# A change to a kernel

A Trainium2 kernel in Tile. Each change is traced through the code before it is run; then its result is given, and at the end why.

## The inputs

From the reference program:

~~~python
D_MODEL = 1024
BATCH = 1
SEQ = 512
DEPTH = 1
CHUNK = 64
N_HEADS = 16
N_KV_HEADS = 4
HEAD_DIM = 64
WINDOW = 128
WINDOW_CHUNKS = WINDOW // CHUNK
N_BUCKETS = 32
MAX_DISTANCE = 128
LRU_WIDTH = D_MODEL
LRU_BLOCKS = 16
LRU_BLOCK = LRU_WIDTH // LRU_BLOCKS
CONV_WIDTH = 4
LRU_C = 8.0
D_FF = 2816
RMS_EPS = 1e-6
Q_W = N_HEADS * HEAD_DIM
KV_W = N_KV_HEADS * HEAD_DIM
IN_W = Q_W + 2 * KV_W + 2 * LRU_WIDTH
N_BRANCHES = 2
NEG_INF = -1e30
kernel_name = "hybrid_rglru_swa_sink_macaron"
_drawn_inputs = setup_inputs
def setup_inputs(seed: int = 0) -> dict:
    key = jax.random.key(seed)
    ks = jax.random.split(key, 32)
    f32 = jnp.float32
    L, D = DEPTH, D_MODEL
    def nrm(k, shape, scale):
        return jax.random.normal(k, shape, f32) * scale
    def gain(k):
        return 1.0 + 0.05 * jax.random.normal(k, (L, D), f32)
    a0 = jax.random.uniform(ks[10], (L, LRU_WIDTH), f32, 0.9, 0.999)
    return {
        "x": jax.random.normal(ks[0], (BATCH, SEQ, D), f32),
        "ffn1_pre_g": gain(ks[1]),
        "ffn1_w1": nrm(ks[2], (L, D, D_FF), D ** -0.5),
        "ffn1_w3": nrm(ks[3], (L, D, D_FF), D ** -0.5),
        "ffn1_w2": nrm(ks[4], (L, D_FF, D), D_FF ** -0.5),
        "ffn1_post_g": gain(ks[5]),
        "mix_pre_g": gain(ks[6]),
        "w_in": nrm(ks[7], (L, D, IN_W), D ** -0.5),
        "conv_w": nrm(ks[8], (L, CONV_WIDTH, LRU_WIDTH), CONV_WIDTH ** -0.5),
        "conv_b": nrm(ks[9], (L, LRU_WIDTH), 0.02),
        "rg_a_w": nrm(ks[11], (L, LRU_BLOCKS, LRU_BLOCK, LRU_BLOCK), LRU_BLOCK ** -0.5),
        "rg_a_b": nrm(ks[12], (L, LRU_WIDTH), 0.1),
        "rg_x_w": nrm(ks[13], (L, LRU_BLOCKS, LRU_BLOCK, LRU_BLOCK), LRU_BLOCK ** -0.5),
        "rg_x_b": nrm(ks[14], (L, LRU_WIDTH), 0.1),
        "lru_lambda": jnp.log(a0) - jnp.log1p(-a0),
        "w_lru_out": nrm(ks[15], (L, LRU_WIDTH, D), LRU_WIDTH ** -0.5),
        "attn_sinks": nrm(ks[16], (L, N_HEADS), 0.5),
        "rel_bias": nrm(ks[17], (N_BUCKETS, N_HEADS), 0.5),
        "w_attn_out": nrm(ks[18], (L, Q_W, D), Q_W ** -0.5),
        "w_gate": nrm(ks[19], (L, D, N_BRANCHES * D), D ** -0.5),
        "b_gate": nrm(ks[20], (L, N_BRANCHES * D), 0.1),
        "w_o": nrm(ks[21], (L, D, D), D ** -0.5),
        "mix_post_g": gain(ks[22]),
        "ffn2_pre_g": gain(ks[23]),
        "ffn2_w1": nrm(ks[24], (L, D, D_FF), D ** -0.5),
        "ffn2_w3": nrm(ks[25], (L, D, D_FF), D ** -0.5),
        "ffn2_w2": nrm(ks[26], (L, D_FF, D), D_FF ** -0.5),
        "ffn2_post_g": gain(ks[27]),
    }
def setup_inputs(seed=0):
    import zlib
    import numpy as np
    out = dict(_drawn_inputs(seed))
    spreads = {}
    factors = {'rg_a_b': 3.773, 'attn_sinks': 8.0, 'ffn2_post_g': 3.935}
    for name, (base, spread) in spreads.items():
        noise = np.random.default_rng([zlib.crc32(name.encode()), seed]).standard_normal(out[name].shape)
        drawn = base * np.exp(spread * noise) if base else spread * noise
        out[name] = __import__('jax').numpy.asarray(drawn.astype(out[name].dtype))
    for name, factor in factors.items():
        out[name] = (out[name] * factor).astype(out[name].dtype)
    return out
~~~

## The kernel

This version passes the check below. Parts that the changes do not touch are left out, as marked.

~~~python
from contextlib import ExitStack
import numpy as np
import concourse.bass as bass
import concourse.tile as tile
from concourse import mybir
from concourse._compat import with_exitstack
from concourse.masks import make_identity
F32 = mybir.dt.float32
F32R = mybir.dt.float32r
AF = mybir.ActivationFunctionType
ALU = mybir.AluOpType
P = 128
SEQ = 512
D = 1024
KT = D // P
D_FF = 2816
FT = D_FF // P
NT = SEQ // P
N_HEADS = 16
N_KV = 4
# ... lines 21 to 40 left out
def hybrid_layer(ctx: ExitStack, tc: tile.TileContext, a: dict, out: bass.AP):
    nc = tc.nc
    act, dve, pool, pe, sp = nc.scalar, nc.vector, nc.gpsimd, nc.tensor, nc.sync
    cp = ctx.enter_context(tc.tile_pool(name="cp", bufs=1))
    sb = ctx.enter_context(tc.tile_pool(name="sb", bufs=NSLOT))
# ... lines 46 to 48 left out
    def slot(shape, dt=F32, name="s"):
        uid[0] += 1
        return sb.tile(shape, dt, tag="slot", name=f"{name}_{uid[0]}")
    def bank(name="ps"):
        uid[0] += 1
        return pp.tile([P, 512], F32, tag="ps", name=f"{name}_{uid[0]}")
    def small(w, name="m", bufs=4):
        uid[0] += 1
        return sm.tile([P, w], F32, tag=f"sm{w}", name=f"{name}_{uid[0]}", bufs={1: 11, 4: 12}.get(w, bufs))
    def f32(ap):
        return ap.bitcast(F32)
    ident = cp.tile([P, P], F32, name="ident")
    vec = cp.tile([P, V_N], F32, name="vec")
    chalf = cp.tile([P, KT], F32, name="chalf")
    cneg = cp.tile([P, KT], F32, name="cneg")
    bhalf = cp.tile([P, 4 * KT + 8], F32, name="bhalf")
    cp.tile([P, 192], F32, name="gap")
    uT = cp.tile([P, 2, KT, SEQ], F32R, name="uT")
    order = []
    def want(name, n):
# ... lines 69 to 74 stand in the diff
        for i in range(n, FT, 2):
# ... lines 76 to 83 stand in the diff
    order += [("xr", i) for i in range(8)]
    order += [("wg", i) for i in range(8)]
    order += [("wk", 0), ("wk", 1), ("wv", 0), ("wv", 1)]
    order += [("wq", 0), ("wq", 1)]
    order += [("xg", i) for i in range(8)]
    att_units = [("lru", 0), ("lru", 1), ("wq", 2), ("wq", 3), ("lru", 2), ("lru", 3), ("wq", 4), ("wq", 5)]
    att_units += [("lru", 4), ("lru", 5), ("lru", 6), ("wq", 6), ("wq", 7), ("lru", 7)]
    att_units += [("wg", i) for i in range(8, 16)]
    order += att_units
    order += [("wao", i) for i in range(8)]
    want("wo", 8)
    want_ffn("w1b", "w3b", NC2)
# ... lines 96 to 102 stand in the diff
            raws[k] = slot([P, D], name=f"raw_{nm}{i}")
            if k in apart:
                n = apart[k]
                src = a[nm][(i - n) * P : (i - n + 2) * P, n * 512 : n * 512 + 512]
                sp.dma_start(out=raws[k].rearrange("p (b c) -> p b c", b=2), in_=src.rearrange("(b p) c -> p b c", p=P))
            else:
                sp.dma_start(out=raws[k], in_=a[nm][i * P : (i + 1) * P, :])
            loaded.add(k)
    def dma_to(n):
        while st["dma"] < min(n, len(order)):
            dma_one(st["dma"])
            st["dma"] += 1
    def split_to(n):
        while st["split"] < min(n, len(order)) and st["split"] not in paired:
            k = st["split"]
            if k in apart:
                st["split"] += 1
                continue
            dma_to(k + 1)
            r = raws.pop(k)
            hi = slot([P, D], F32R, name="whi")
            lo = slot([P, D], F32R, name="wlo")
            act.activation(hi, r, AF.Copy)
            dve.tensor_tensor(out=lo, in0=r, in1=f32(hi), op=ALU.subtract)
            pairs[k] = (hi, lo)
            st["split"] += 1
    def get(nm, i, ahead=2, rawahead=3):
        k = st["get"]
        assert order[k] == (nm, i), (order[k], nm, i)
        dma_to(k + 1 + ahead)
        split_to(k + 1 + ahead)
        dma_to(st["split"] + rawahead)
        st["get"] += 1
        return pairs.pop(k)
    due = []
    now = [0]
    def later(n, fn, rank=1):
        uid[0] += 1
        due.append((now[0] + n, rank, uid[0], fn))
    def point(flush=False):
        now[0] += 1
        while True:
            first = min((d[0] for d in due), default=None)
            if first is None or (first > now[0] and not flush):
                return
            item = min(d for d in due if d[0] == first) if flush else min((d for d in due if d[0] <= now[0]), key=lambda d: d[1:])
            due.remove(item)
            item[3]()
# ... lines 151 to 153 left out
    def mm_feat(ps, w, c0=0, c1=SEQ, xh=None, xl=None):
        wh, wl = w
# ... lines 156 to 169 left out
    def mm_tok(acc, x, t, w, first, last, ns=(0, 1)):
        wh, wl = w
        c = slice(t * P, (t + 1) * P)
        for n in ns:
            s = slice(n * 512, (n + 1) * 512)
            pe.matmul(acc[n], x[:, 0, c], wh[:, s], start=first, stop=False, skip_group_check=True)
            pe.matmul(acc[n], x[:, 0, c], wl[:, s], start=False, stop=False, skip_group_check=True)
            pe.matmul(acc[n], x[:, 1, c], wh[:, s], start=False, stop=last, skip_group_check=True)
    def rstd_of(ssq, scale=1.0, during=lambda: None):
        n = ssq.shape[-1]
        v, s, r, e, r2 = (small(n, x) for x in ("v", "s", "r", "e", "r2"))
# ... lines 181 to 192 left out
    def bcast(name):
        t = slot([P, D], name=f"bc_{name}")
        src = a[name]
        pool.dma_start(out=t, in_=bass.AP(tensor=src.tensor, offset=src.offset, ap=[[0, P], [1, D]]))
        return t
    def post_norm(acc, res, gpost, scale, dst, after=None):
# ... lines 199 to 221 left out
        sp.dma_start(out=keep[t], in_=res)
# ... lines 223 to 237 left out
    def transpose_out(banks, t, xf=None):
        c = slice(t * P, (t + 1) * P)
        for half, ps in enumerate(banks):
            ks = slice(half * 4, half * 4 + 4)
# ... lines 242 to 250 left out
    def tok_gemm(nm, xs, n, R, gpost_name, scale, gpre_name, first, h_src, h_dst, x_to=None, xf=None):
        F = n - R
        acc = {}
# ... lines 254 to 258 left out
        pre = min(2, F)
# ... lines 260 to 279 left out
    def tok_finish(nm, xs, n, F, acc, w, gpost_name, scale, gpre_name, first, h_src, h_dst, x_to, xf):
# ... lines 281 to 298 left out
        for t in range(NT):
# ... lines 300 to 302 left out
            if not gpre_name:
                o = slot([P, D], name="o")
                def store(nn, c, t=t, o=o):
                    sp.dma_start(out=out[t * P : (t + 1) * P, c], in_=o[:, c])
                post_norm(acc[t], res.pop(t), gpost, scale, o, store)
# ... lines 308 to 315 left out
            us[t] = norms(acc[t], t, res.pop(t), gpost, scale, gpre, h_dst)
# ... lines 317 to 325 left out
        for i, key in enumerate(first):
            ws.append(get(*key, ahead=len(first) - 1 - i, rawahead=2))
            bs.append(bank("f"))
            mm_feat(bs[i], ws[i], 0, 256)
            if i == 0:
                tr = transpose_mm(us[t - 1])
                us[t] = norms(acc[t], t, res.pop(t), gpost, scale, gpre, h_dst)
                transpose_out(tr, t - 1, xf)
        transpose_out(transpose_mm(us[t]), t, xf)
        get_ahead()
# ... lines 336 to 398 stand in the diff
                hi, lo, src = pend.pop(0)
                dve.tensor_tensor(out=lo, in0=src, in1=f32(hi), op=ALU.subtract)
        def hi_part(p, src):
# ... lines 402 to 442 stand in the diff
            cur = min(cur, due_ - W2_LEAD) - cost / W2_FILL
            if fn:
                todo.append((cur, due_, fn, k))
        for at_, due_, fn, k in reversed(todo):
# ... lines 447 to 457 stand in the diff
            for t in tt:
                if t not in acc:
# ... lines 460 to 540 stand in the diff
            w[k] = take(k)
            for t in range(NT):
                mm_tok(acc[t], hid[k], t, w[k], False, False)
                if t % 2:
                    point()
        keep_ = keep
        point(True)
        keep_.clear()
        return tok_finish(nm, hid, FT, F, acc, w, gpost_name, scale, gpre_name, first, h_src, h_dst, None, None)
# ... lines 550 to 570 stand in the diff
                    self.f[self.done] = None
                    self.done += 1
                    continue
                hT = slot([P, 2, SEQ], F32R, name="hT")
                split2(hT[:, 0, :], hT[:, 1, :], self.f[self.done])
                self.f[self.done] = None
                self.t[self.done] = hT
# ... lines 578 to 580 left out
    QH = 4 * P
    def mm_s(wa, x, ps, more=False):
        wh, wl = wa
        for k in range(4):
            s = slice(k * P, (k + 1) * P)
            xh, xl = x(0, k), x(1, k)
            first = k == 0 and not more
            pe.matmul(ps, wh[:, s], xh, start=first, stop=False, skip_group_check=True)
            pe.matmul(ps, wl[:, s], xh, start=False, stop=False, skip_group_check=True)
            pe.matmul(ps, wh[:, s], xl, start=False, stop=k == 3, skip_group_check=True)
        point()
    class Pairs:
        def __init__(self, na, nb, f0, X, hid):
            self.jobs = [(nm, f) for f in range(f0, FT, 2) for nm in (na, nb)]
            self.na, self.X, self.hid = na, X, hid
            self.k0 = order.index((na, f0))
            self.w, self.c1 = {}, {}
        def raws(self, m):
            k = self.k0 + 2 * len(self.jobs)
            dma_to(min(self.k0 + 2 * m + 2, k) + max(0, m + 1 - len(self.jobs)))
        def prep(self, m, i):
# ... lines 602 to 609 left out
            W = self.w[m]
            (ra, rb), (s12, s34) = W["r"], W["s"]
            a11, a12, a21, a22 = ra[:, :QH], ra[:, QH:], rb[:, :QH], rb[:, QH:]
            def both(src, w=2 * QH):
                hi = slot([P, w], F32R, name="whi")
                lo = slot([P, w], F32R, name="wlo")
# ... lines 616 to 636 left out
        def run(self, tail, hooks={}):
            X = self.X
            assert st["get"] == st["split"] == self.k0, (st, self.k0)
            st["get"] = st["split"] = self.k0 + 2 * len(self.jobs)
            last = lambda: None
            for n, (nm, f) in enumerate(self.jobs):
                W = self.w.pop(n)
                first = nm == self.na
# ... lines 645 to 690 left out
                def last(W=W, bu=bu, c=c, f=f, first=first):
# ... lines 692 to 710 left out
    def load_w(u, kp):
        nm, i = order[u]
        c = slice(kp * 2 * P, (kp + 1) * 2 * P)
        sp.dma_start(out=raw3[u][:, c], in_=a[nm][i * P : (i + 1) * P, c])
# ... lines 715 to 717 left out
    for _ in range(WARM):
        pe.matmul(psw, warm[:, :P], warm, start=True, stop=True)
    load_x(0, act)
    sp.dma_start(out=vec, in_=a["vec"])
    for kp in range(KT // 2):
# ... lines 723 to 731 left out
        sp.dma_start(out=xs[t], in_=x_t[t])
    hid, X1 = Hidden("w2a"), {}
# ... lines 734 to 746 left out
    def split_first(u, kp):
        c = slice(kp * 2 * P, (kp + 1) * 2 * P)
        hi, lo = pair3[u]
        split2(hi[:, c], lo[:, c], raw3[u][:, c])
    for k in range(KT):
# ... lines 752 to 760 left out
        s_ = slice(k * P, (k + 1) * P)
        for (hi, lo), p_ in zip(pair3, ps):
# ... lines 763 to 783 left out
    p1 = unit("w1a", 2)
# ... lines 785 to 798 left out
    hid.f += [silu_mul(ps[0], ps[1], Rb), silu_mul(ps[2], ps[3], Rb)]
    for i, at_ in ((3, P0A), (4, P0B)):
        later(at_, lambda i=i: pairs_a.prep(0, i))
    def softplus(at0, at1):
        lam = vec[:, V_LAM : V_LAM + KT]
        z = [small(KT, "z", 5) for _ in range(5)]
# ... lines 805 to 807 left out
        steps = []
        def tt(o, x, y):
            steps.append(lambda: dve.tensor_tensor(out=o, in0=x, in1=y, op=ALU.mult))
        def ts(o, x, s1, s2, op0, op1=None):
            kw = {"op1": op1} if op1 else {}
            steps.append(lambda: dve.tensor_scalar(out=o, in0=x, scalar1=s1, scalar2=s2, op0=op0, **kw))
        ts(z[2], z[1], 2.0, None, ALU.add)
        steps.append(lambda: dve.reciprocal(z[2], z[2]))
        tt(z[1], z[1], z[2])
        tt(z[2], z[1], z[1])
        ts(z[3], z[2], 1.0 / 17, 1.0 / 15, ALU.mult, ALU.add)
        for c in (13, 11, 9, 7, 5, 3, 1):
            tt(z[3], z[3], z[2])
            ts(z[3], z[3], 1.0 / c, None, ALU.add)
        tt(z[3], z[3], z[1])
        ts(z[4], lam, -1.0, 0.0, ALU.mult, ALU.max)
        steps.append(lambda: dve.scalar_tensor_tensor(out=z[3], in0=z[3], scalar=2.0, in1=z[4], op0=ALU.mult, op1=ALU.add))
        ts(chalf, z[3], 2.0, None, ALU.mult)
        ts(cneg, z[3], -4.0, None, ALU.mult)
        ts(bhalf, vec[:, V_BA : V_BG + 16], 0.5, None, ALU.mult)
        later(at0, heads)
        for i, step in enumerate(steps):
            later(at1 + i, step, 4)
# ... lines 831 to 837 stand in the diff
    def pair_view(p):
        return lambda e, k: p[e][:, k, :]
    def sums(xf):
        t = [slot([P, 4, 256], name="T") for _ in range(4)]
        dve.tensor_tensor(out=t[0], in0=xf[0, 1], in1=xf[0, 0], op=ALU.subtract)
        dve.tensor_tensor(out=t[2], in0=xf[1, 1], in1=xf[0, 1], op=ALU.subtract)
        dve.tensor_tensor(out=t[1], in0=xf[1, 1], in1=t[0], op=ALU.subtract)
        dve.tensor_tensor(out=t[3], in0=xf[1, 0], in1=t[1], op=ALU.subtract)
        return t
    def to_slots(src):
        p = slot([P, 4, 256], F32R, name="Xh"), slot([P, 4, 256], F32R, name="Xl")
        split2(p[0], p[1], src)
        return pair_view(p)
    def to_uT(src, hh, th):
        v = [uT[:, e, 4 * hh : 4 * hh + 4, th * 256 : th * 256 + 256] for e in range(2)]
        split2(v[0], v[1], src)
        return uview(hh, th)
    xn, tn = {(hh, th): slot([P, 4, 256], name="xn") for hh in range(2) for th in range(2)}, []
    def norm_x(k):
        for th in range(2):
            c = slice(th * 256, th * 256 + 256)
# ... lines 859 to 863 left out
    later(6, lambda: xts.clear())
    later(6, lambda: tn.extend(sums(xn)))
    later(7, lambda: X1.update(b11=to_slots(xn[0, 0])))
    later(9, lambda: X1.update(t1=to_slots(tn[0])))
    later(11, lambda: X1.update(t2=to_slots(tn[1])))
# ... lines 869 to 887 left out
    hid = None
    def rg_load():
# ... lines 890 to 894 left out
        hi = slot([P, KT, P], F32R, name="rghi")
        lo = slot([P, KT, P], F32R, name="rglo")
# ... lines 897 to 901 left out
    def hcol(base, i, r=slice(0, P)):
# ... lines 903 to 908 left out
        for sh in (1, 2, 3):
# ... lines 910 to 912 left out
    def rg_gates(i):
# ... lines 914 to 919 left out
        def products():
            ps = bank("r"), bank("i")
            lo_, hi_ = slice(0, 64), slice(64, P)
            for w_, x_ in ((0, 0), (1, 0), (0, 1)):
                for p_, r in zip(ps, (lo_, hi_)):
                    pe.matmul(p_, rgw[w_][r, i, :], xs[r, x_, :], start=w_ == x_ == 0, stop=x_ == 1)
            def gates():
                for o, p_, src, base in ((lo_, ps[0], lo_, V_BA), (hi_, ps[1], hi_, V_BA), (lo_, ps[0], hi_, V_BX), (hi_, ps[1], lo_, V_BX)):
                    act.activation((t if base == V_BA else ig)[o, :], p_[src, :], AF.Tanh, scale=0.5, bias=hcol(base, i, o))
                dve.scalar_tensor_tensor(out=ig, in0=ig, scalar=1.0, in1=xc, op0=ALU.add, op1=ALU.mult)
            later(1, gates, 2)
        later(RG_LAG, products)
    def rg_decay(i):
# ... lines 933 to 936 left out
        def factors():
            dve.scalar_tensor_tensor(out=ig, in0=e, scalar=1.0, in1=ig, op0=ALU.add, op1=ALU.mult)
            dve.scalar_tensor_tensor(out=e, in0=e, scalar=1.0, in1=t, op0=ALU.add, op1=ALU.mult)
            dve.tensor_scalar(out=e, in0=e, scalar1=-1.0, scalar2=1.0, op0=ALU.mult, op1=ALU.add)
        later(1, factors, 3)
    def rg_scan(i):
        s0, s1 = lru[i]
        t, ig, a_ = s0[:, 1, :], s1[:, 0, :], s1[:, 1, :]
        act.activation(t, t, AF.Sqrt, scale=0.25)
        def scan():
            dve.tensor_tensor(out=ig, in0=t, in1=ig, op=ALU.mult)
            dve.tensor_tensor_scan(t, a_, ig, 0.0, op0=ALU.mult, op1=ALU.add)
# ... lines 949 to 954 stand in the diff
        later(p, lambda i=i: rg_gates(i))
    for i in range(8):
        later(DECAY_AT[i], lambda i=i: rg_decay(i), 3)
        later(SCAN_AT[i], lambda i=i: rg_scan(i), 3)
    xr_ps = dict(enumerate(bs))
    for i in range(4, 8):
        xr_ps[i] = unit("xr", i)
    gz = {}
    def gate_out(i, ps):
        if i % 2 == 0:
            gz[i // 2] = slot([P, 2, SEQ], name="g")
        act.activation(gz[i // 2][:, i % 2, :], ps, AF.Tanh, scale=0.5, bias=hcol(V_BG, i))
    for i in range(8):
        ps = unit("wg", i)
        later(1, lambda i=i, ps=ps: gate_out(i, ps))
    KS = {}
    def k_out(i, ps):
        ks = {r0: slot([P, 2, SEQ], F32R, name="KS") for r0 in (0, 64)}
        for r0, k_ in ks.items():
            act.activation(k_[0:64, 0, :], ps[r0 : r0 + 64, :], AF.Copy)
            act.activation(k_[64:128, 0, :], ps[r0 : r0 + 64, :], AF.Copy)
        for r0, k_ in ks.items():
            dve.tensor_tensor(out=k_[r0 : r0 + 64, 1, :], in0=ps[r0 : r0 + 64, :], in1=f32(k_[r0 : r0 + 64, 0, :]), op=ALU.subtract)
        for r0, k_ in ks.items():
            o0 = 64 - r0
            act.activation(k_[o0 : o0 + 64, 1, :], f32(k_[r0 : r0 + 64, 1, :]), AF.Copy)
            KS[2 * i + r0 // 64] = k_
    for i in range(2):
        ps = unit("wk", i)
        later(1, lambda i=i, ps=ps: k_out(i, ps))
    wv = [get("wv", i) for i in range(2)]
# ... lines 986 to 989 left out
    for t in range(NT):
        ps = bank("v")
        c = slice(t * P, (t + 1) * P)
        o = ps[:, :256]
        for k in range(KT):
            wh, wl = wv[k // 4]
            s = slice((k % 4) * 256, (k % 4 + 1) * 256)
            pe.matmul(o, uT[:, 0, k, c], wh[:, s], start=k == 0, stop=False)
            pe.matmul(o, uT[:, 0, k, c], wl[:, s], start=False, stop=False)
            pe.matmul(o, uT[:, 1, k, c], wh[:, s], start=False, stop=k == KT - 1)
        later(1, lambda t=t, o=o: v_out(t, o))
        point()
    QS = {}
    def q_out(i, ps):
        q_ = slot([P, 2, SEQ], F32R, name="QS")
        sc = HD ** -0.5
        for j, r0 in ((0, 0), (1, 64)):
            act.activation(q_[0:64, j, :], ps[r0 : r0 + 64, :], AF.Copy, scale=sc)
        for j, r0 in ((0, 0), (1, 64)):
            dve.scalar_tensor_tensor(out=q_[64:128, j, :], in0=ps[r0 : r0 + 64, :], scalar=sc, in1=f32(q_[0:64, j, :]), op0=ALU.mult, op1=ALU.subtract)
# ... lines 1010 to 1012 left out
        later(1, lambda i=i, ps=ps: q_out(i, ps))
    ys = []
    def y_out(i, ps):
        t = slot([P, 2, SEQ], name="ge")
        act.activation(t[:, 0, :], ps, AF.Gelu_apprx_tanh)
        dve.tensor_tensor(out=t[:, 1, :], in0=t[:, 0, :], in1=lru.pop(i)[:, 1, :], op=ALU.mult)
# ... lines 1019 to 1024 stand in the diff
    def ya_out(i, ps):
        m = gz[i // 2][:, i % 2, :]
        dve.scalar_tensor_tensor(out=m, in0=m, scalar=1.0, in1=ps, op0=ALU.add, op1=ALU.mult)
    BT, OH, OL, at = {}, {}, {}, {}
    def bias_load(g):
# ... lines 1030 to 1035 left out
    def att_s(g, j):
# ... lines 1037 to 1043 left out
        for hp in range(2):
# ... lines 1045 to 1051 left out
            pss.append(ps)
# ... lines 1053 to 1087 left out
    def att_o(g, j, PH, PL, kts):
# ... lines 1089 to 1098 left out
        def out():
            lo = slot([64, 512], name="ol")
            if j % 2:
                dve.tensor_copy(lo, ps[64:128, :])
            else:
                act.activation(lo, ps[64:128, :], AF.Copy)
            o = slot([P, 2, P], name="o")
            hi_, lo_ = (x.rearrange("p (pr par q) -> p pr par q", pr=2, par=2) for x in (ps[0:64, :], lo))
            for par, r0 in ((0, 0), (1, 64)):
                dve.tensor_tensor(out=o[r0 : r0 + 64, :, :], in0=hi_[:, :, par, :], in1=lo_[:, :, par, :], op=ALU.add)
            later(1, lambda: split(o))
        def split(o):
            act.activation(OH[g][:, :, cq], o, AF.Copy)
            pool.tensor_tensor(out=OL[g][:, :, cq], in0=o, in1=f32(OH[g][:, :, cq]), op=ALU.subtract)
        later(ATT_LAG[5], out)
    steps = [(g, j) for g in range(N_KV) for j in range(4)]
    def emit_step(n):
        g, j = steps[n]
# ... lines 1117 to 1119 left out
    w_lru = get("lru", 0)
    point(True)
    bias_load(0)
    for n in range(len(steps)):
        later(1 + int(n * ATT_STEP) + (n >= 4), lambda n=n: emit_step(n))
    for nm, i in att_units:
        if nm == "lru":
            w = get(nm, i) if i else w_lru
            ps = bank("f")
            mm_feat(ps, w, xh=[y[:, 0, :] for y in ys], xl=[y[:, 1, :] for y in ys])
            later(1, lambda i=i, ps=ps: ya_out(i, ps))
            if i == 7:
                ys.clear()
            continue
        ps = unit(nm, i)
        if nm == "wq":
            later(1, lambda i=i, ps=ps: q_out(i, ps))
        else:
# ... lines 1138 to 1143 stand in the diff
    def mg_out(i, ps):
        t = gz[4 + i // 2][:, i % 2, :]
        dve.scalar_tensor_tensor(out=t, in0=t, scalar=1.0, in1=ps, op0=ALU.add, op1=ALU.mult)
        dve.tensor_tensor(out=t, in0=t, in1=gz[i // 2][:, i % 2, :], op=ALU.add)
        m = slot([P, 2, SEQ], F32R, name="mg")
        act.activation(m[:, 0, :], t, AF.Copy, scale=0.5)
        dve.scalar_tensor_tensor(out=m[:, 1, :], in0=t, scalar=0.5, in1=f32(m[:, 0, :]), op0=ALU.mult, op1=ALU.subtract)
        mg.append(m)
    for i in range(8):
        if i:
            w = get("wao", i)
        ps = bank("f")
        mm_feat(ps, w, xh=xh, xl=xl)
        later(1, lambda i=i, ps=ps: mg_out(i, ps))
    del xh, xl, OH, OL, KS, QS, BT
    xf = {(hh, th): slot([P, 4, 256], name="xf") for hh in range(2) for th in range(2)}
    bs = tok_gemm("wo", mg, KT, RO, "mix_post_g", 1.0, "ffn2_pre_g", [("w1b", 0), ("w3b", 0), ("w1b", 1), ("w3b", 1)], h1, h2, xf=xf)
    hid = Hidden("w2b")
    X2, tn = {"b11": uview(0, 0), "b21": uview(1, 0), "b22": uview(1, 1)}, []
    later(1, lambda: hid.f.append(silu_mul(bs[0], bs[1])))
    later(2, lambda: hid.f.append(silu_mul(bs[2], bs[3])))
    later(1, lambda: tn.extend(sums(xf)))
    later(2, lambda: xf.clear())
    for i in range(3):
        later(2 + i, lambda i=i: X2.update({f"t{i + 1}": to_slots(tn[i])}))
    pairs_b = Pairs("w1b", "w3b", NC2, X2, hid)
    end = 2 * 2 * (NC2 - 2)
    for i, at_ in enumerate((end - 7, end - 4, end - 3, end - 2, end - 1)):
        later(at_, lambda i=i: pairs_b.prep(0, i))
    later(end, lambda: pairs_b.prep(1, 0))
    swiglu_units("w1b", "w3b", 2, NC2, hid)
    point(True)
    X2["t4"] = to_uT(tn[3], 0, 1)
    tn.clear()
    pairs_b.run(w2_ahead)
    X2 = pairs_b = None
    w2_gemm("w2b", hid, "ffn2_post_g", 0.5, None, [], h2, None)
CONV_AT = (0, 1, 2, 4, 5, 6, 8, 10)
RG_AT = (7, 11, 13, 15, 17, 19, 21, 23)
WARM = 9
ATT_STEP = 2.2
ATT_LAG = (1, 1, 4, 1, 3, 1)
RG_LAG = 2
DECAY_AT = (11, 15, 17, 19, 21, 23, 25, 27)
SCAN_AT = (29, 29, 30, 30, 31, 31, 32, 32)
# ... lines 1189 to 1195 stand in the diff
W2_FLUSH = 2.5
NC1 = 6
NC2 = 4
def _cols(w):
    k, f = w.shape
    return np.ascontiguousarray(w.reshape(k // P, P, f // P, P).transpose(2, 1, 0, 3)).reshape(-1, k)
def _chan(v):
    return v.reshape(-1, P).T
def kernel(**inputs):
# ... lines 1205 to 1207 left out
    x = i["x"].reshape(SEQ, D)
    w_in = i["w_in"][0]
    wv = w_in[:, 1280:1536].reshape(2, 4, P, 256).transpose(0, 2, 1, 3).reshape(2 * P, D)
# ... lines 1211 to 1218 left out
    host = {
        "x": x, "xT": x.T, "vec": vec, "onehot": _onehot(), "rel_bias": i["rel_bias"],
        "w1a": _cols(i["ffn1_w1"][0]), "w3a": _cols(i["ffn1_w3"][0]), "w2a": i["ffn1_w2"][0],
        "wq": _cols(w_in[:, :1024]), "wk": _cols(w_in[:, 1024:1280]), "wv": wv,
        "xr": _cols(w_in[:, 1536:2560]), "xg": _cols(w_in[:, 2560:]),
        "rg_a_w": i["rg_a_w"][0], "rg_x_w": i["rg_x_w"][0],
        "lru": _cols(i["w_lru_out"][0]), "wao": _cols(i["w_attn_out"][0]), "wg": _cols(i["w_gate"][0]),
# ... lines 1226 to 1242 left out
~~~

## The check

Each version is built for the chip and then run in the instruction-level simulator with its race detector on. The run must end, and the outputs must be finite and agree with the reference within bounds. A version can fail by a data race, a semaphore race, a deadlock, NaN or inf, wrong values, a read of memory that it has not written, or a refusal by the build. The simulator fills memory that was never written with NaN and refuses most reads of bytes that still belong to an earlier tile. Tile gives a tile its slot at its first write; tiles of one tag take their slots in the order in which the code first writes them, while other ready work may be reordered; a deadlock over slots is found when the kernel is built.

## Change 1, to the kernel above

~~~diff
--- before.py
+++ after.py
@@ -69,6 +69,7 @@
         order.extend((name, i) for i in range(n))
     paired = set()
     apart = {}
+    loaded = set()
     def want_ffn(na, nb, n):
         for i in range(n):
             order.extend([(na, i), (nb, i)])
@@ -76,8 +77,9 @@
             paired.update(range(len(order), len(order) + 4))
             order.extend([(na, i), (na, i + 1), (nb, i), (nb, i + 1)])
     def want_w2(name):
-        first, n = W2[name][:2]
-        apart.update((len(order) + first + i, i % 2) for i in range(2 * n))
+        first, ns = W2[name][:2]
+        apart.update((len(order) + first + i, i % 2) for i in range(2 * sum(ns)))
+        loaded.update(len(order) + f + 1 for f in PRE.get(name, ()))
         want(name, FT)
     want_ffn("w1a", "w3a", NC1)
     want_w2("w2a")
@@ -96,7 +98,6 @@
     want_w2("w2b")
     st = {"dma": 0, "split": 0, "get": 0}
     raws, pairs = {}, {}
-    loaded = set()
     def dma_one(k):
         if k not in loaded:
             nm, i = order[k]
@@ -336,63 +337,73 @@
         for w_, b in zip(ws, bs):
             mm_feat(b, w_, 256, 512)
         return bs
+    def t12_of(r1, r2):
+        s = slot([P, D], name="T12")
+        dve.tensor_tensor(out=s[:, :QH], in0=r2[:, :QH], in1=r1[:, :QH], op=ALU.subtract)
+        dve.tensor_tensor(out=s[:, QH:], in0=r2[:, QH:], in1=s[:, :QH], op=ALU.subtract)
+        return s
+    def t34_of(r1, r2):
+        dve.tensor_tensor(out=r2[:, :QH], in0=r2[:, QH:], in1=r2[:, :QH], op=ALU.subtract)
+        dve.tensor_tensor(out=r1[:, QH:], in0=r1[:, QH:], in1=r1[:, :QH], op=ALU.subtract)
+        dve.tensor_tensor(out=r1[:, QH:], in0=r1[:, QH:], in1=r2[:, :QH], op=ALU.subtract)
+    PRE_TILES = {}
+    def pre_pair(nm, f, at0, step):
+        made = PRE_TILES.setdefault(nm, {})
+        dram = [tc.dram_tile([P, D], F32, name=f"pre_{nm}{f}_{i}") for i in range(5)]
+        made[f] = [dram[:2], *dram[2:]]
+        r, t = [], {}
+        def load():
+            for n in range(2):
+                r.append(slot([P, D], name="rawp"))
+                src = a[nm][f * P : (f + 2) * P, n * 512 : n * 512 + 512]
+                sp.dma_start(out=r[n].rearrange("p (b c) -> p b c", b=2), in_=src.rearrange("(b p) c -> p b c", p=P))
+        def hi(name, src, w=QH):
+            if w == D:
+                t[name] = slot([P, D], F32R, name="ph"), slot([P, D], F32R, name="pl")
+            else:
+                x = slot([P, 2, QH], F32R, name="pb")
+                t[name] = x[:, 0, :], x[:, 1, :], x
+            t[name] = *t[name], src
+            act.activation(t[name][0], src, AF.Copy)
+        def lo(name):
+            x = t[name]
+            dve.tensor_tensor(out=x[1], in0=x[-1], in1=f32(x[0]), op=ALU.subtract)
+        def store(i, name):
+            x = t.pop(name)
+            if i == 0:
+                for d, y in zip(dram[:2], x):
+                    sp.dma_start(out=d, in_=f32(y))
+            else:
+                sp.dma_start(out=dram[i + 1], in_=f32(x[2].rearrange("p a b -> p (a b)")))
+        def sums34():
+            t34_of(*r)
+            hi("t3", r[1][:, :QH])
+        steps = [
+            (load,),
+            (),
+            (lambda: hi("t12", t12_of(*r), D),),
+            (lambda: lo("t12"), lambda: hi("b22", r[1][:, QH:])),
+            (lambda: store(0, "t12"), lambda: lo("b22")),
+            (sums34, lambda: store(1, "b22")),
+            (lambda: lo("t3"), lambda: hi("t4", r[0][:, QH:])),
+            (lambda: store(2, "t3"), lambda: lo("t4"), lambda: r.clear()),
+            (lambda: store(3, "t4"),),
+        ]
+        for i, fns in enumerate(steps):
+            later(at0 + i * step, lambda fns=fns: [fn() for fn in fns], 4)
+    def pre_at(where):
+        for nm, f, at_, step in PRE_AT.get(where, ()):
+            pre_pair(nm, f, at_, step)
     def w2_gemm(nm, hid, gpost_name, scale, gpre_name, first, h_src, h_dst):
-        W2_A, W2_S, RF, W2_FILL = W2[nm]
+        W2_A, sizes, RF, W2_FILL = W2[nm]
+        n0, F = W2_A + 2 * sum(sizes), FT - RF
         base = order.index((nm, 0))
         acc = {t: [bank("acc"), bank("acc")] for t in range(2)}
         w, H, W = {}, {}, {}
-        pairs_ = list(range(W2_A, W2_A + 2 * W2_S, 2))
-        def regions():
-            for j in range(4):
-                for e in range(2):
-                    yield uT[:, e, 2 * j : 2 * j + 2, :].rearrange("p a b -> p (a b)")
-        free_uT = list(regions())
-        def room(name):
-            return free_uT.pop(0) if free_uT else slot([P, D], F32R, name=name)
-        def h_plain(f):
-            H[f] = {"c": (room("ch"), room("cl"))}
-            return H[f]["c"], hid.c[f].rearrange("p a b -> p (a b)")
-        def h_sums(f):
-            c = hid.c.pop(f)
-            if any(x[0] is H[f]["c"][0] for x in pend):
-                flush()
-            a11, a12, a21, a22 = c[:, 0, :256], c[:, 1, :256], c[:, 0, 256:], c[:, 1, 256:]
-            dve.tensor_tensor(out=a22, in0=a21, in1=a22, op=ALU.add)
-            dve.tensor_tensor(out=a21, in0=a11, in1=a21, op=ALU.subtract)
-            dve.tensor_tensor(out=a11, in0=a22, in1=a11, op=ALU.subtract)
-            dve.tensor_tensor(out=a12, in0=a12, in1=a11, op=ALU.subtract)
-            H[f]["s"] = (room("sh"), room("sl"))
-            return H[f]["s"], c.rearrange("p a b -> p (a b)")
-        def raw(f):
-            if f not in W:
-                k = base + f
-                dma_to(k + 2)
-                W[f] = {"r": (raws.pop(k), raws.pop(k + 1))}
-            return W[f]["r"]
-        def whole(f, a, b, src):
-            hi, lo = slot([P, D], F32R, name="bh"), slot([P, D], F32R, name="bl")
-            W[f][a] = (hi[:, :QH], lo[:, :QH])
-            W[f][b] = (hi[:, QH:], lo[:, QH:])
-            return (hi, lo), src
-        def w_b1(f):
-            return whole(f, "b11", "b21", raw(f)[0])
-        def w_t12(f):
-            r1, r2 = raw(f)
-            s = slot([P, D], name="T12")
-            dve.tensor_tensor(out=s[:, :QH], in0=r2[:, :QH], in1=r1[:, :QH], op=ALU.subtract)
-            dve.tensor_tensor(out=s[:, QH:], in0=r2[:, QH:], in1=s[:, :QH], op=ALU.subtract)
-            return whole(f, "t1", "t2", s)
-        def w_t34(f):
-            r1, r2 = raw(f)
-            dve.tensor_tensor(out=r2[:, :QH], in0=r2[:, QH:], in1=r2[:, :QH], op=ALU.subtract)
-            dve.tensor_tensor(out=r1[:, QH:], in0=r1[:, QH:], in1=r1[:, :QH], op=ALU.subtract)
-            dve.tensor_tensor(out=r1[:, QH:], in0=r1[:, QH:], in1=r2[:, :QH], op=ALU.subtract)
-            return whole(f, "t3", "b22", r2)
-        def w_t4(f):
-            r1 = W[f].pop("r")[0]
-            t = slot([P, 2, QH], F32R, name="t4")
-            W[f]["t4"] = (t[:, 0, :], t[:, 1, :])
-            return W[f]["t4"], r1[:, QH:]
+        groups, f = [], W2_A
+        for n in sizes:
+            groups.append(list(range(f, f + 2 * n, 2)))
+            f += 2 * n
         pend = []
         def flush():
             while pend:
@@ -402,41 +413,119 @@
             act.activation(p[0], src, AF.Copy)
             return (*p, src)
         def task(fn, f):
-            one = fn(f)
-            if one is not None:
-                one = hi_part(*one)
+            new = [hi_part(*x) for x in fn(f)]
             flush()
-            if one is not None:
-                pend.append(one)
+            pend.extend(new)
+        spare = [uT[:, e, 2 * j : 2 * j + 2, :].rearrange("p a (b c) -> p (a b) c", b=2) for j in range(4) for e in range(2)]
+        lent = {}
+        def room(*key):
+            if spare:
+                lent[key] = spare.pop(0)
+                return lent[key]
+            return slot([P, 4, 256], F32R, name=f"h{key[0]}")
+        def quarters(f):
+            return hid.c[f].rearrange("p a (b c) -> p (a b) c", b=2)
+        def h_two(f, kind, i, j):
+            t = room(kind, f, i)
+            H[f, kind, i], H[f, kind, j] = (t[:, 0, :], t[:, 2, :]), (t[:, 1, :], t[:, 3, :])
+            return (t[:, :2, :], t[:, 2:, :]), quarters(f)[:, i : j + 1 : j - i, :]
+        def h_plain(f):
+            t = slot([P, 2, 256], F32R, name="h3")
+            H[f, "c", 3] = t[:, 0, :], t[:, 1, :]
+            return [h_two(f, "c", 0, 2), (H[f, "c", 3], quarters(f)[:, 3, :])]
+        def h_sums(f):
+            c = hid.c[f]
+            if any(x[0] is H[f, "c", 3][0] for x in pend):
+                flush()
+            a11, a12, a21, a22 = c[:, 0, :256], c[:, 1, :256], c[:, 0, 256:], c[:, 1, 256:]
+            dve.tensor_tensor(out=a22, in0=a21, in1=a22, op=ALU.add)
+            dve.tensor_tensor(out=a21, in0=a11, in1=a21, op=ALU.subtract)
+            dve.tensor_tensor(out=a11, in0=a22, in1=a11, op=ALU.subtract)
+            dve.tensor_tensor(out=a12, in0=a12, in1=a11, op=ALU.subtract)
+            return [h_two(f, "s", 0, 3)]
+        def h_rest(f):
+            one = h_two(f, "s", 1, 2)
+            hid.c.pop(f)
+            return [one]
+        def h_done(*keys):
+            for f, kind, j in keys:
+                H.pop((f, kind, j))
+            for k in [k for k in lent if not any((k[1], k[0], j) in H for j in range(4))]:
+                spare.append(lent.pop(k))
+        def raw(f):
+            k = base + f
+            if f not in W:
+                dma_to(k + 2)
+                W[f] = {"r": [raws.pop(k), raws.pop(k + 1, None)]}
+            return W[f]["r"]
+        def whole(f, a, b, src):
+            hi, lo = slot([P, D], F32R, name="bh"), slot([P, D], F32R, name="bl")
+            W[f][a] = (hi[:, :QH], lo[:, :QH])
+            W[f][b] = (hi[:, QH:], lo[:, QH:])
+            return (hi, lo), src
+        def block(f, a, src):
+            t = slot([P, 2, QH], F32R, name=a)
+            W[f][a] = t[:, 0, :], t[:, 1, :]
+            return W[f][a], src
+        def w_b1(f):
+            r = raw(f)[0]
+            if f in pre:
+                del W[f]["r"]
+            return [whole(f, "b11", "b21", r)]
+        def w_t12(f):
+            r1, r2 = raw(f)
+            return [whole(f, "t1", "t2", t12_of(r1, r2))]
+        def w_b22(f):
+            return [block(f, "b22", raw(f)[1][:, QH:])]
+        def w_t3(f):
+            r1, r2 = raw(f)
+            t34_of(r1, r2)
+            return [block(f, "t3", r2[:, :QH])]
+        def w_t4(f):
+            return [block(f, "t4", W[f].pop("r")[0][:, QH:])]
+        def w_load(f, i):
+            src = pre[f][i]
+            if i == 0:
+                (hi, lo), _ = whole(f, "t1", "t2", None)
+                sp.dma_start(out=f32(hi), in_=src[0])
+                sp.dma_start(out=f32(lo), in_=src[1])
+            else:
+                t = slot([P, 2, QH], F32R, name=("b22", "t3", "t4")[i - 1])
+                W[f][("b22", "t3", "t4")[i - 1]] = t[:, 0, :], t[:, 1, :]
+                sp.dma_start(out=f32(t.rearrange("p a b -> p (a b)")), in_=src)
         def tile_(k):
             dma_to(base + k + 1)
             hT = slot([P, 2, SEQ], F32R, name="hT")
-            one = hi_part((hT[:, 0, :], hT[:, 1, :]), hid.f[k])
-            hid.f[k] = None
+            c, hid.f[k] = hid.f[k], None
             hid.t[k] = hT
-            p = slot([P, D], F32R, name="whi"), slot([P, D], F32R, name="wlo")
-            two = hi_part(p, raws.pop(base + k))
-            pairs[base + k] = p
+            p = pairs[base + k] = slot([P, D], F32R, name="whi"), slot([P, D], F32R, name="wlo")
             st["split"] = base + k + 1
-            flush()
-            pend.extend((one, two))
-        n0, F = W2_A + 2 * W2_S, FT - RF
-        PT, PB = 5.44, 1.36 * W2_S
+            return [((hT[:, 0, :], hT[:, 1, :]), c), (p, raws.pop(base + k))]
+        pre = PRE_TILES.get(nm, {})
+        PT = 5.44
         ta = PT * W2_A
-        tb = ta + 7 * PB
-        tf = tb + PT * (F - n0)
         plan = [(PT * k, 1.75, tile_, k) for k in range(2, W2_A)]
-        for i, f in enumerate(pairs_):
-            d = 0.68 * i
-            plan += [(ta + d, 1.14, h_plain, f), (ta + d, 1.14, w_b1, f), (ta + 2 * PB + d, 2.5, h_sums, f), (ta + 2 * PB + d, 2.4, w_t12, f)]
-            plan += [(ta + 4 * PB + d, 3.0, w_t34, f), (ta + 6 * PB + d, 0.6, w_t4, f)]
-        plan += [(tb + PT * (k - n0), 1.75, tile_, k) for k in range(n0, F)]
+        loads = []
+        times = [PT / 2 * i for i in range(1, 2 * W2_A + 1)]
+        for g in groups:
+            PB = 1.36 * len(g)
+            for i, f in enumerate(g):
+                d = 0.68 * i
+                plan += [(ta + d, 1.1, h_plain, f), (ta + d, 1.22, w_b1, f)]
+                plan += [(ta + 2 * PB + d, 2.1, h_sums, f), (ta + 4 * PB + d, 0.7, h_rest, f)]
+                if f in pre:
+                    loads += [(ta + p * PB + d, f, j) for j, p in enumerate((2, 4, 5, 6))]
+                else:
+                    plan += [(ta + 2 * PB + d, 2.6, w_t12, f), (ta + 4 * PB + d, 0.7, w_b22, f)]
+                    plan += [(ta + 5 * PB + d, 2.8, w_t3, f), (ta + 6 * PB + d, 0.7, w_t4, f)]
+            plan += [(ta + PB * (p + 0.5 * i + 0.5) + 1.5, 0.61, None, 0) for p in range(1, 7) for i in range(2)]
+            times += [ta + PB / 2 * i for i in range(1, 15)]
+            ta += 7 * PB
+        tf = ta + PT * (F - n0)
+        plan += [(ta + PT * (k - n0), 1.75, tile_, k) for k in range(n0, F)]
         plan += [(tf + 0.68 * (k - F), 1.75, tile_, k) for k in range(F, FT)]
-        plan += [(ta + PB * (p + 0.5 * i + 0.5) + 1.5, 0.61, None, 0) for p in range(1, 7) for i in range(2)]
         plan.sort(key=lambda x: x[0])
-        times = [PT / 2 * i for i in range(1, 2 * W2_A + 1)]
-        times += [ta + PB / 2 * i for i in range(1, 15)]
-        times += [tb + PT / 2 * i for i in range(1, 2 * (F - n0) + 1)]
+        times += [ta + PT / 2 * i for i in range(1, 2 * (F - n0) + 1)]
         cur = 1e9
         todo = []
         for due_, cost, fn, k in reversed(plan):
@@ -447,11 +536,32 @@
             m = max(1, sum(x <= at_ for x in times))
             later(m, lambda fn=fn, k=k: task(fn, k), 1)
             later(max(m, sum(x <= due_ - W2_FLUSH for x in times)), flush, 3)
+        for due_, f, j in loads:
+            later(max(1, sum(x <= due_ - W2_LOAD for x in times)), lambda f=f, j=j: w_load(f, j), 2)
         def take(k):
             assert st["get"] == base + k and base + k in pairs, (k, st)
             st["get"] += 1
             dma_to(base + k + W2_RAW)
             return pairs.pop(base + k)
+        keep = {}
+        def cp(name, src):
+            if name not in keep:
+                keep[name] = slot([P, 2, 512], name="kp")
+            return keep[name]
+        def out_copy(name, i, src):
+            t = cp(name, src)
+            act.activation(t[:, i, :], src, AF.Copy)
+        def add_in(b, name, i, out=None):
+            dve.tensor_tensor(out=b if out is None else out, in0=b, in1=keep[name][:, i, :], op=ALU.add)
+        def plain(k, t):
+            mm_tok(acc[t], hid[k], t, w[k], k == 0, k == W2_A - 1)
+            if k == W2_A - 1:
+                if t:
+                    out_copy("z" if t < 2 else "y", t % 2, acc[t][1])
+                if t == 1:
+                    out_copy("z", 0, acc[0][1])
+            if t % 2:
+                point()
         for k in range(2):
             w[k] = take(k)
         for tt in ((0, 1), (2, 3)):
@@ -460,81 +570,70 @@
                     acc[t] = [bank("acc"), bank("acc")]
             for k in range(2):
                 for t in tt:
-                    mm_tok(acc[t], hid[k], t, w[k], k == 0, False)
-                    if t % 2:
-                        point()
-        keep = {}
-        def cp(name, src):
-            if name not in keep:
-                keep[name] = slot([P, 2, 512], name="kp")
-            return keep[name]
-        def out_copy(name, i, src):
-            t = cp(name, src)
-            act.activation(t[:, i, :], src, AF.Copy)
-        def add_in(b, name, i):
-            dve.tensor_tensor(out=b, in0=b, in1=keep[name][:, i, :], op=ALU.add)
+                    plain(k, t)
         for k in range(2, W2_A):
             w[k] = take(k)
             for t in range(NT):
-                mm_tok(acc[t], hid[k], t, w[k], False, k == W2_A - 1)
-                if k == W2_A - 1:
-                    if t:
-                        out_copy("z" if t < 2 else "y", t % 2, acc[t][1])
-                    if t == 1:
-                        out_copy("z", 0, acc[0][1])
-                if t % 2:
-                    point()
+                plain(k, t)
         X, Z, Wb, Y = ([acc[i][0] for i in (0, 1)], [acc[i][1] for i in (0, 1)], [acc[i][0] for i in (2, 3)], [acc[i][1] for i in (2, 3)])
         for k in range(W2_A):
             w.pop(k)
-        st["get"] += 2 * W2_S
-        def prod(b, i, ak, bk, start):
-            for n_, f in enumerate(pairs_):
-                wh, wl = W[f][bk]
-                kind, blk = ak
-                h, l = H[f][kind]
-                c = slice(blk * 256 + i * P, blk * 256 + i * P + P)
-                s_ = start and n_ == 0
-                pe.matmul(b, h[:, c], wh, start=s_, stop=False, skip_group_check=True)
-                pe.matmul(b, h[:, c], wl, start=False, stop=False, skip_group_check=True)
-                pe.matmul(b, l[:, c], wh, start=False, stop=n_ == W2_S - 1, skip_group_check=True)
-        def drop(*ks):
-            for f in pairs_:
-                for k_ in ks:
-                    W[f].pop(k_)
+        st["get"] += 2 * sum(sizes)
         def fin(n, fn):
             later(n, fn, 0)
-        for i in range(2):
-            prod(Y[i], i, ("c", 0), "b11", True)
-            out_copy("a", i, Y[i])
-            point()
-        for i in range(2):
-            prod(X[i], i, ("c", 2), "b21", False)
-            fin(1, lambda i=i: add_in(X[i], "a", i))
-            point()
-        for i in range(2):
-            prod(Z[i], i, ("s", 3), "t1", True)
-            dve.tensor_tensor(out=keep["y"][:, i, :], in0=Z[i], in1=keep["y"][:, i, :], op=ALU.add)
-            point()
-        drop("b11", "b21")
-        for i in range(2):
-            prod(Y[i], i, ("s", 0), "t2", False)
-            dve.tensor_tensor(out=keep["z"][:, i, :], in0=Y[i], in1=keep["z"][:, i, :], op=ALU.add)
-            point()
-        for i in range(2):
-            prod(Z[i], i, ("s", 2), "b22", False)
-            fin(1, lambda i=i: add_in(Z[i], "z", i))
-            point()
-        drop("t1", "t2")
-        for i in range(2):
-            prod(Y[i], i, ("s", 1), "t3", False)
-            out_copy("u", i, Y[i])
-            fin(1, lambda i=i: add_in(Y[i], "y", i))
-            point()
-        for i in range(2):
-            prod(Wb[i], i, ("c", 3), "t4", False)
-            fin(1, lambda i=i: add_in(Wb[i], "u", i))
-            point()
+        for g in groups:
+            last = g is groups[-1]
+            def prod(b, i, kind, j, bk, start):
+                for n_, f in enumerate(g):
+                    wh, wl = W[f][bk]
+                    h, l = H[f, kind, j]
+                    c = slice(i * P, i * P + P)
+                    pe.matmul(b, h[:, c], wh, start=start and n_ == 0, stop=False, skip_group_check=True)
+                    pe.matmul(b, h[:, c], wl, start=False, stop=False, skip_group_check=True)
+                    pe.matmul(b, l[:, c], wh, start=False, stop=n_ == len(g) - 1, skip_group_check=True)
+            def drop(hs, *ks):
+                h_done(*((f, *h) for f in g for h in hs))
+                for f in g:
+                    for k_ in ks:
+                        W[f].pop(k_)
+            def into(name, i, b, last=last):
+                add_in(b, name, i, None if last else keep[name][:, i, :])
+            for i in range(2):
+                prod(Y[i], i, "c", 0, "b11", True)
+                out_copy("a", i, Y[i])
+                point()
+            for i in range(2):
+                prod(X[i], i, "c", 2, "b21", False)
+                fin(1, lambda i=i: add_in(X[i], "a", i))
+                point()
+            drop((("c", 0), ("c", 2)), "b11", "b21")
+            for i in range(2):
+                prod(Z[i], i, "s", 3, "t1", True)
+                dve.tensor_tensor(out=keep["y"][:, i, :], in0=Z[i], in1=keep["y"][:, i, :], op=ALU.add)
+                point()
+            for i in range(2):
+                prod(Y[i], i, "s", 0, "t2", False)
+                dve.tensor_tensor(out=keep["z"][:, i, :], in0=Y[i], in1=keep["z"][:, i, :], op=ALU.add)
+                point()
+            drop((("s", 3), ("s", 0)), "t1", "t2")
+            for i in range(2):
+                prod(Z[i], i, "s", 2, "b22", False)
+                fin(1, lambda i=i: into("z", i, Z[i]))
+                point()
+            drop((("s", 2),), "b22")
+            for i in range(2):
+                prod(Y[i], i, "s", 1, "t3", False)
+                out_copy("u", i, Y[i])
+                fin(1, lambda i=i: into("y", i, Y[i]))
+                point()
+            drop((("s", 1),), "t3")
+            for i in range(2):
+                prod(Wb[i], i, "c", 3, "t4", False)
+                fin(1, lambda i=i: add_in(Wb[i], "u", i))
+                point()
+            drop((("c", 3),), "t4")
+            if not last:
+                point()
         H.clear()
         W.clear()
         for k in range(n0, F):
@@ -550,21 +649,28 @@
     def get_ahead():
         split_to(st["get"] + 2)
         dma_to(st["split"] + 3)
-    def silu_mul(ps1, ps3, R=None):
+    def silu_mul(ps1, ps3, R=None, hid=None):
         t = slot([P, 2, SEQ], name="sw")
+        f = len(hid.f) if hid else None
+        if f is not None and f in hid.apart:
+            if f - f % 2 not in hid.c:
+                hid.c[f - f % 2] = slot([P, 2, SEQ], name="cc")
+            o = hid.c[f - f % 2][:, f % 2, :]
+        else:
+            o = t[:, 1, :]
         if R is None:
             act.activation(t[:, 0, :], ps1, AF.Silu)
-            dve.tensor_tensor(out=t[:, 1, :], in0=ps3, in1=t[:, 0, :], op=ALU.mult)
+            dve.tensor_tensor(out=o, in0=ps3, in1=t[:, 0, :], op=ALU.mult)
         else:
             dve.tensor_tensor(out=t[:, 0, :], in0=ps1, in1=R, op=ALU.mult)
             dve.tensor_tensor(out=t[:, 1, :], in0=ps3, in1=R, op=ALU.mult)
             act.activation(t[:, 0, :], t[:, 0, :], AF.Silu)
-            dve.tensor_tensor(out=t[:, 1, :], in0=t[:, 1, :], in1=t[:, 0, :], op=ALU.mult)
-        return t[:, 1, :]
+            dve.tensor_tensor(out=o, in0=t[:, 1, :], in1=t[:, 0, :], op=ALU.mult)
+        return o
     class Hidden:
         def __init__(self, nm):
             self.f, self.t, self.c, self.done = [], {}, {}, 0
-            self.apart = range(W2[nm][0], W2[nm][0] + 2 * W2[nm][1])
+            self.apart = range(W2[nm][0], W2[nm][0] + 2 * sum(W2[nm][1]))
         def to(self, n):
             while self.done < min(n, len(self.f)):
                 if self.done in self.apart:
@@ -831,7 +937,7 @@
     def swiglu_units(na, nb, f0, f1, hid, R=None, p1=None):
         for f in range(f0, f1):
             p1, p3 = p1 or unit(na, f), unit(nb, f)
-            later(1, lambda p1=p1, p3=p3: hid.f.append(silu_mul(p1, p3, R)))
+            later(1, lambda p1=p1, p3=p3: hid.f.append(silu_mul(p1, p3, R, hid)))
             p1 = None
     def uview(hh, th):
         return lambda e, k: uT[:, e, 4 * hh + k, th * 256 : th * 256 + 256]
@@ -949,6 +1055,7 @@
             lru[i] = s0
         later(SCAN_LAG[i], scan, 3)
     lru = {}
+    pre_at("xr")
     for i, p in enumerate(CONV_AT):
         later(p, lambda i=i: conv(xr_ps[i], i))
     for i, p in enumerate(RG_AT):
@@ -1019,6 +1126,7 @@
         y = slot([P, 2, SEQ], F32R, name="y")
         split2(y[:, 0, :], y[:, 1, :], t[:, 1, :])
         ys.append(y)
+    pre_at("xg")
     for i in range(8):
         ps = unit("xg", i)
         later(1, lambda i=i, ps=ps: y_out(i, ps))
@@ -1138,6 +1246,7 @@
             later(1, lambda i=i, ps=ps: gate_out(i, ps))
     w = get("wao", 0)
     point(True)
+    pre_at("wao")
     xh = [OH[k // 2][:, k % 2, :] for k in range(KT)]
     xl = [OL[k // 2][:, k % 2, :] for k in range(KT)]
     mg = []
@@ -1189,7 +1298,10 @@
 SCAN_LAG = (1, 2, 2, 3, 3, 4, 4, 5)
 NSLOT = 43
 RO = 6
-W2 = {"w2a": (6, 4, 6, 0.95), "w2b": (10, 4, 4, 0.95)}
+W2 = {"w2a": (6, (4,), 6, 0.95), "w2b": (2, (3, 4), 4, 0.95)}
+PRE = {"w2b": (2, 4, 6)}
+PRE_AT = {"xr": [("w2b", 2, 2, 2)], "xg": [("w2b", 4, 1, 2)], "wao": [("w2b", 6, 1, 1)]}
+W2_LOAD = 14
 P0A, P0B = 6, 8
 W2_LEAD = 2.5
 W2_RAW = 4
~~~

### Trace

1. Hunks in order.
- `loaded` moves up; `want_w2` takes `sum(ns)` and marks `f + 1` of `PRE` as loaded.
- New `t12_of`, `t34_of`, `pre_pair`, `pre_at`: tag "slot" tiles, five `tc.dram_tile` per pair, SP DMAs.
- `w2_gemm`: groups, `spare`/`lent` views of `uT`, `h_two`, `h_rest`, `w_b22`, `w_t3`, `w_load`, new plan and times.
- `task` takes lists; `plain` holds the PSUM copies; the group loop adds `into`, `drop`, `h_done`.
- `silu_mul(..., hid)` writes into `hid.c`; `Hidden.apart` widened.
- `pre_at` calls before xr, xg, wao; constants `W2`, `PRE`, `PRE_AT`, `W2_LOAD`.

2. Ranges. w2b: W2_A=2, n0=16, F=18, groups [2,4,6] and [8,10,12,14], apart 2..15. w2a: n0=14, F=16, one group [6,8,10,12]. With `loaded` holding base+3, +5, +7, `raw(f)` pops only k and `raws.pop(k + 1, None)` gives None; for f in `pre` only `w_b1` uses it. `split_to` skips apart entries, so no pop of a missing key. Closed.

3. `pre_pair` layout. `made[f] = [dram[:2], dram[2], dram[3], dram[4]]`; `store(1..3)` writes `dram[i + 1]`, and `w_load(j)` reads `pre[f][j]`: b22, t3, t4 agree. For halves, `t[name]` is (hi, lo, x, src), so `x[2]` is the tile and `x[-1]` the source. Order: `hi("b22")` step 3, `lo` step 4, `t34_of` step 5, which alters only `r2[:, :QH]` and `r1[:, QH:]`; `t12_of` has read the originals in step 2. Values match the inline path. For "wao" (at 1, step 1) steps fall on points 1..9; eight wao units supply points through `mm_feat`, whose point count is left out. The DRAM write and later read are on tracked tiles, ordered by Tile.

4. The `w_load` operand. The lines are `sp.dma_start(out=f32(hi), in_=src[0])` and `out=f32(t.rearrange(...))`, on tiles declared `F32R`, later read by `pe.matmul(b, h[:, c], wh, ...)` as float32r. The Trainium skill, "DMA: Bandwidth & Descriptors", says a float32r destination always counts as a cast and only the GpSimd queue casts; the `f32` view makes it a plain fp32 copy, legal on SP. Every other printed writer of a float32r operand (`act.activation(hi, r, AF.Copy)`, `out=lo`) writes under the float32r type; among the printed lines this is the first fp32-typed producer of a float32r matmul operand. Whether the build refuses that, the Trainium skill does not say. The bytes are already rounded values, so numbers are right. The question stays open as a build risk.

5. `silu_mul` into `hid.c`. For w2b: `bs` give f=0,1 without `hid`; `swiglu_units("w1b","w3b",2,4,hid)` gives f=2 (`len(hid.f)`=2 if both earlier appends ran, due at +1 and +2, before the first unit's +1 after two units), allocating `hid.c[2]` and writing half 0, then f=3 half 1. `if hid` on a `Hidden` without `__len__` is true. `Hidden.to` sets `f[done] = None` and keeps the list length. The lines between 550 and 570 that handle apart entries show no copy in the diff context. For w2a, f=2..5 are below 6, so unchanged. Pairs for f≥4 fill `hid.c` in left-out lines; `cc` has shape `[P, 2, SEQ]`, as `h_sums` expects. Consistent.

6. `h_two` slices. Quarters: 0=a11, 1=a21, 2=a12, 3=a22 (a·2+b). `(0,2)`: `0:3:2` gives 0,2; `(0,3)`: `0:4:3` gives 0,3; `(1,2)`: `1:3:1`. Hi goes to t[0], t[1], lo to t[2], t[3]; `H[i]=(t0,t2)`, `H[j]=(t1,t3)`. Right pairing, same block numbers as the old `blk*256`. The spare view `p a (b c) -> p (a b) c` merges since a steps 512 = 2·256.

7. Pending lo against in-place sums. `h_plain` leaves two entries in `pend` reading `c`; `h_sums` checks `x[0] is H[f,"c",3][0]`; `hi_part` returns `(*p, src)` with `p` that same tuple, so identity holds and the flush precedes the overwrite. `w_t3` runs `t34_of` before `flush`: pending b22 reads `r2[:, QH:]` (unchanged); a pending `w_b1` lo reads r1 whole, but `w_t12` of the same f ran as a task between, flushing it. `w_t12` pending reads `s`. Closed.

8. Reuse of `uT` regions. `h_done` returns a region only when no `H` key of that (f, kind) remains; a region lent whose kind is not yet popped stays. For "c", key 3 lives until the t4 product, so c regions return late; for "s", keys (s,f,0) and (s,f,1) return together when all four are gone, or after drop (s3,s0) if `h_rest` had not run, which it has by due 4·PB−2.5. A returned region has had all its matmuls emitted, and its lo was flushed before them by `flush` at due−W2_FLUSH. Rewrites are WAR on `uT`, tracked.

9. First use of `uT` in w2b. ta=10.88; `h_plain` tasks start at point ≥1 inside `w2_gemm`, after `pairs_b.run` emitted its reads of `uT`. Order holds in program order.

10. Accumulation across groups. With W2_A=2, `plain(1,t)` copies Z to z (t=1) and Y to y (t=2,3). Group 1: Y start=True P1, copied to a; X += P2, then `add_in(X,"a")` writes PSUM by VectorE. The Trainium skill, "PSUM — Partial Sum Buffer", says such writes leave the written-bits alone; X's bits stay set, so group 2's start=False adds on. Each acc has its own bank, so start=True on Y or Z clears nothing of X or Wb. In group 1 `into` adds Z to keep z and Y to keep y instead of PSUM; group 2 restarts Y and Z with start=True, and the last adds keep back. Sum is complete.

11. Timing of `fin`. `into` binds `last` by default, but the lambda looks up `into` late. `fin(1)` fires at the following `point()` (now+1, rank 0), inside the same iteration, so the group's own `into` is used. `into("y", i, Y[i])` precedes the next group's start. `a` and `u` are rewritten only after their reads. The extra `point()` for non-last: `times` has 14 per group while group 1 emits 15, so group 2's tasks come one point early; harmless.

12. Availability of keys. Group 1: ta=10.88, PB=4.08; points 1..4 at 2.72..10.88. `h_plain(2)` due 10.88, start ≤8.38 → m≤3, before the product after point 4. f=6: due 12.24, m≤3, flush at ≤9.74 → 3. Loads: t12 due 19.04−14=5.04 → point 1; `W[f]` must exist. `w_load(2,0)` calls `whole`, which does `W[f][a] = ...`, at rank 2 after rank-1 tasks of the same point. `w_b1(2)` must run at point 1. Backward schedule: w_b1(6) 9.74−1.28=8.46; h_plain(6) 7.30; w_b1(4) 6.01; h_plain(4) 4.86; w_b1(2) 3.57 at the latest → m=1. Load for f=4: 5.72 → point 2; w_b1(4) ≤6.01 → m≤2. f=6: 6.40 → point 2; w_b1(6) at 8.46 would be m=3, unless later items push it back.

13. Push-back. Next items: h_sums at 19.04, 19.72, 20.40 (cost 2.21 each) and None at 18.70, 20.74. Reverse: None 20.74 → ≤17.60; h_sums(6) 15.39; h_sums(4) 13.18; h_sums(2) 10.97; None 18.70 → 10.33; w_b1(6) min(10.33, 9.74). Later: h_rest(2) at 27.2, None 22.78, 24.82, 26.86, and group 2's prep from ta=39.44 (four h_plain, w_b1: 9.8). From 38.98: down to 29.2, with Nones at 39.10, 37.06 onward: seven more Nones and three h_rest between 39.10 and 24.82. Further pressure from group 2's h_sums and w_t12 (19.8, due 50.3..52.4, None 49.1): 49.86−0.64(None 51.8)−19.8=29.4, less 0.64 → 28.8, and its later tasks: t3 11.8 from 66.2, b22/rest 5.9, six Nones 3.9 → about 44.6, below 49.86 by 5.2. So about 23.6; less 9.8 → 13.8; ten Nones 6.4, three h_rest 2.2, three h_sums 6.6 → about −1; w_b1(6) falls below zero, m=1. All `W[f]` exist; no KeyError. Step 12's worry closes.

14. Slot pressure. Step 13 packs prep early: group 1's pre tiles, group 2's raws (8) and splits, hid tiles and c tiles share 43 slots; eight `uT` spares relieve some. The total rests on left-out lines and cannot be formed; a build-time deadlock is possible, not shown.

15. Weighing. Indices, values and PSUM bits trace correctly. Open risks: the fp32-typed DMA into float32r operands (build), and slots. No fault is certain from printed lines. The riskiest access is `w_load`, whose values are closed by `store` copying already split tiles. A pass is forecast, with refusal next.

Verdict before the run: it passes the check (chance of passing: 57 in 100).

### Result

The version deadlocked.

~~~text
DeadlockException: Deadlock detected!
Tile hs_2236_10636 (needed by I-10637, InstActivation from kernel.py::413) is waiting for a slot of tag 'slot' of pool 'sb' (bufs=43); all of that tag's slots are held by bh_2205_10517, bh_2214_10547, bh_2225_10589, bh_2231_10611, bl_2206_10518, bl_2215_10548, bl_2226_10590, cc_1845_8653, cc_1877_8899, cc_1909_9145, cc_1941_9391, cc_1973_9637, cc_2005_9883, cc_2036_10127, h3_2177_10386, h3_2180_10394, h3_2183_10403, h3_2201_10509, h3_2210_10538, h3_2217_10563, h3_2227_10602, hc_2202_10510, hc_2211_10539, hc_2218_10564, hc_2228_10603, hs_2198_10479, kp_2189_10448, kp_2199_10489, kp_2200_10507,  [cut]
If the tiles on a line above must be live at the same time, raise bufs= for their tag or give some of them another tag.
  line 1350, in kernel: with tile.TileContext(nc) as tc:
~~~

## Trying a fix

I-10637, the copy by which `h_sums(8)` first writes hs_2236, finds all 43 slots held; 29 holders are readable, the rest cut. The new packing of two groups places group 2's tasks far back: `h_plain` and `w_b1` of 8 to 14 at points 5 to 9, `h_sums(8)` at point 10, where `spare` is empty. Their `flush` puts a DVE write of the last `bl` behind hs_2236, ahead of the DVE adds after group 1's t2 product. The t3 product needs those adds, so hs_2198, the h3 tiles and likely the cut t3 and t4 stay held. A repair can start group 2's tiles after those adds, its sums after `drop` returns `uT` regions; the placement of `m` serves both, while more slots would cost SBUF.

~~~diff
--- before.py
+++ after.py
@@ -507,7 +507,11 @@
         plan = [(PT * k, 1.75, tile_, k) for k in range(2, W2_A)]
         loads = []
+        floors = {}
         times = [PT / 2 * i for i in range(1, 2 * W2_A + 1)]
         for g in groups:
             PB = 1.36 * len(g)
+            if g is not groups[0]:
+                backs = ((h_plain, 6), (w_b1, 6), (h_sums, 1), (w_t12, 1))
+                floors.update(((task_, f), len(times) - back) for task_, back in backs for f in g)
             for i, f in enumerate(g):
                 d = 0.68 * i
@@ -534,5 +538,5 @@
                 todo.append((cur, due_, fn, k))
         for at_, due_, fn, k in reversed(todo):
-            m = max(1, sum(x <= at_ for x in times))
+            m = max(1, floors.get((fn, k), 0), sum(x <= at_ for x in times))
             later(m, lambda fn=fn, k=k: task(fn, k), 1)
             later(max(m, sum(x <= due_ - W2_FLUSH for x in times)), flush, 3)
~~~

Group 2's plain blocks now start at point 12, after the adds of the t2 product, so group 1's remaining products can run and free their tiles: about 10 slots stay, 24 come, one more holds `u`. Sums start at point 17 with five `uT` regions back, before their product after point 23. `w2a` has one group and is untouched. Open risks are the left-out finish and faults after scheduling, such as the fp32-typed loads; a pass is somewhat likelier than not. Chance of passing: 64 in 100.

The patched version passed the check.

The run confirms the cure for the check: the patched version passed, though it was not run on a chip. It gives up overlap: group 2's plain blocks no longer start at points 5 to 9, nor its sums at 10. The readable holders agree with the chain told above. The list is sorted as far as it can be read, and it shows no `bh` of group 1 and no `b22`, so the t2 and b22 products had run. hs_2198 and group 1's three `h3` tiles still waited for the t3 and t4 products. Neither floor was tested alone. A third group would need mending, since `len(times)` omits the extra `point()` after each earlier group, so its floors would come one point early.

## Why change 1 failed

By the check's rules, a tile takes its slot at its first write and waits until one of its tag is free; tiles of a tag are first written in code order. Work placed early therefore must not wait for a slot when the work that frees one stands behind that write or needs something that does. Before the change `w2_gemm` had a single group, so no later group's preparation could take slots during its products.

On a chip. The build stops while the instructions are being ordered, so no program exists and nothing reaches a chip.

The trace in hindsight. Step 14 went wrong: "The total rests on left-out lines and cannot be formed." A lower bound could be formed from printed lines. Step 13 had already moved group 2's preparation into group 1. At group 2's first `h_sums` that gives 7 slots of hidden tiles (group 2's four `cc` and at least three for f=16..21; group 1's are freed by `h_rest`), 7 `h3`, 7 `bh`/`bl` (the last `bl` is still pending), 3 `kp` (z, y, a), 4 `hc` and the `hs` of group 1's last `h_rest`, for which no `uT` region was left: 29 slots, as many as the message shows. Group 2's eight raws and group 1's three `t3` and three `t4` tiles make 43; its `b22` tiles come on top until their product has run. Step 15 inherited the error when it forecast a pass. The "eight `uT` spares" of step 14 do relieve group 1, but its nine `hc` and `hs` tiles use them up, and none returns before the t3 product, so group 2's first `h_sums` finds none.

Step 13 puts group 1's `None` entries 0.2 too late (the first two are due at 18.50 and 20.54, not 18.70 and 20.74) and subtracts ten of them where there are twelve; its "about −1" is rough, and its conclusion stands. The `f32` DMA into float32r tiles (step 4) is untouched in the patched version, which builds and passes.

To carry over. When a change makes a scheduler prepare a later group's operands during an earlier group, count the live tiles of the shared tag at that point, one full slot per tile however small, and compare even a lower bound with `bufs`. A full tag alone is no deadlock: ask as well whether the work that would free a slot stands behind the write that waits for one.
